# A change to a kernel

A Trainium2 kernel in raw Bass. Each change is traced through the code before it is run; then its result is given, and at the end why.

## The inputs

From the reference program:

~~~python
D_MODEL = 2048
BATCH = 1
SEQ = 512
DEPTH = 1
CHUNK = 64
HEAD_DIM = 64
EPS = 1e-6
MASK_VALUE = -1e30
A_Q_HEADS = 16
A_KV_HEADS = 4
A_GROUP = A_Q_HEADS // A_KV_HEADS
A_WINDOW = 128
A_WINDOW_CHUNKS = A_WINDOW // CHUNK
ROPE_THETA = 500000.0
ROT_DIM = HEAD_DIM // 4
B_HEADS = 16
B_LEFT_CHUNKS = 8
B_BAND = (B_LEFT_CHUNKS + 1) * CHUNK
REL_MIN = -(CHUNK - 1)
REL_MAX = 256
N_REL = REL_MAX - REL_MIN + 1
A_Q_W = A_Q_HEADS * HEAD_DIM
A_KV_W = A_KV_HEADS * HEAD_DIM
B_W = B_HEADS * HEAD_DIM
IN_W = A_Q_W + 2 * A_KV_W + 3 * B_W + 2 * D_MODEL
PEER_HEADS = 8
PEER_KEYS = 128
PEER_EXPERTS = PEER_KEYS * PEER_KEYS
PEER_QDIM = 256
PEER_HALF = PEER_QDIM // 2
PEER_TOPK = 16
TOKEN_BLOCK = 128
kernel_name = "hybrid_swa_sink_chunkrel_peer"
_drawn_inputs = setup_inputs
def setup_inputs(seed: int = 0) -> dict:
    key = jax.random.key(seed)
    ks = jax.random.split(key, 20)
    f32 = jnp.float32
    nrm = lambda k, shape, sc: jax.random.normal(k, shape, f32) * sc
    L = DEPTH
    return {
        'x': nrm(ks[0], (BATCH, SEQ, D_MODEL), 1.0),
        'norm1_gain': 1.0 + nrm(ks[1], (L, D_MODEL), 0.02),
        'w_in': nrm(ks[2], (L, D_MODEL, IN_W), D_MODEL ** -0.5),
        'b_gate': nrm(ks[3], (L, 2 * D_MODEL), 0.02),
        'q_norm_a': 1.0 + nrm(ks[4], (L, HEAD_DIM), 0.02),
        'k_norm_a': 1.0 + nrm(ks[5], (L, HEAD_DIM), 0.02),
        'attn_sinks': nrm(ks[6], (L, A_Q_HEADS), 0.5),
        'q_norm_b': 1.0 + nrm(ks[7], (L, HEAD_DIM), 0.02),
        'k_norm_b': 1.0 + nrm(ks[8], (L, HEAD_DIM), 0.02),
        'rel_bias': nrm(ks[9], (L, B_HEADS, N_REL), 0.1),
        'w_branch_a': nrm(ks[10], (L, A_Q_W, D_MODEL), A_Q_W ** -0.5),
        'w_branch_b': nrm(ks[11], (L, B_W, D_MODEL), B_W ** -0.5),
        'w_out': nrm(ks[12], (L, D_MODEL, D_MODEL), D_MODEL ** -0.5),
        'norm2_gain': 1.0 + nrm(ks[13], (L, D_MODEL), 0.02),
        'peer_w_query': nrm(ks[14], (L, D_MODEL, PEER_HEADS * PEER_QDIM), D_MODEL ** -0.5),
        'peer_sub_keys1': nrm(ks[15], (L, PEER_HEADS, PEER_KEYS, PEER_HALF), PEER_HALF ** -0.5),
        'peer_sub_keys2': nrm(ks[16], (L, PEER_HEADS, PEER_KEYS, PEER_HALF), PEER_HALF ** -0.5),
        'peer_down': nrm(ks[17], (L, PEER_EXPERTS, D_MODEL), D_MODEL ** -0.5),
        'peer_up': nrm(ks[18], (L, PEER_EXPERTS, D_MODEL), PEER_HEADS ** -0.5),
    }
def setup_inputs(seed=0):
    import zlib
    import numpy as np
    out = dict(_drawn_inputs(seed))
    spreads = {}
    factors = {'norm1_gain': 4.901,
     'b_gate': 8.0,
     'q_norm_a': 8.0,
     'k_norm_a': 7.778,
     'attn_sinks': 8.0,
     'q_norm_b': 8.0,
     'k_norm_b': 8.0,
     'rel_bias': 3.658,
     'norm2_gain': 8.0}
    for name, (base, spread) in spreads.items():
        noise = np.random.default_rng([zlib.crc32(name.encode()), seed]).standard_normal(out[name].shape)
        drawn = base * np.exp(spread * noise) if base else spread * noise
        out[name] = __import__('jax').numpy.asarray(drawn.astype(out[name].dtype))
    for name, factor in factors.items():
        out[name] = (out[name] * factor).astype(out[name].dtype)
    return out
~~~

## The kernel

This version passes the check below. Parts that the changes do not touch are left out, as marked.

~~~python
import numpy as np
import concourse.bass as bass
from concourse import mybir
from contextlib import ExitStack
D = 2048
S = 512
P = 128
CT = D // P
TT = S // P
HD = 64
EPS = 1e-6
A_PAIRS = 8
B_PAIRS = 8
A_QW, A_KVW, B_W = 1024, 256, 1024
N_GATE = 2 * CT
HEADS = 8
TOPK = 16
KEYS = 128
EXPERT_TILES = 128
# ... lines 20 to 26 left out
B_QUERY = B_OUT + 16
B_DOWN = B_QUERY + 16
B_UP = B_DOWN + EXPERT_TILES
N_BLOCKS = B_UP + 4 * GROUPS
XT = 32
TD = S - P - XT
# ... lines 33 to 48 stand in the diff
TURN_X = PAIRS
DOT_X = TURN_X + 1
ADD_X = DOT_X + NX
ADD_3 = ADD_X + NX
N_ITEMS = ADD_3 + PAIRS
T_ACT = T_GATES + (ADD_X - 1 - FIRST_ROWS) * 3 // 4 + 1
ITEM_TILE = [T_GATES + (i - FIRST_ROWS) * 3 // 4 if i < ADD_X else T_ACT + 1 + (i - ADD_X) * 25 // 32
             for i in range(FIRST_ROWS, N_ITEMS)]
tile_of = lambda i: ITEM_TILE[i - FIRST_ROWS]
# ... lines 58 to 63 stand in the diff
MAIN, AUX, SC, TR, YB = 0, 2, 3, 5, 7
KS, GB, PROD, SCR, SUMS, SPREAD, ROWS = 2, 2, 3, 3, 6, 7, 4
F32, F32R, U32 = mybir.dt.float32, mybir.dt.float32r, mybir.dt.uint32
# ... lines 67 to 73 stand in the diff
def repeat(eng, n, body, first=0):
    body(first)
    if n - first == 2:
# ... lines 77 to 80 left out
def build(nc, x_t, w_stream, small, keys_t, rel_ext, consts, down_rows, up_rows, out):
    ctx = ExitStack()
    with ctx:
        sem = lambda name: ctx.enter_context(nc.semaphore(name))
        K = 1024
        BASE = 16512
        def at(name, kb, cols, dt=F32):
            return nc.alloc_sbuf_tensor_at(name, [P, cols], dt, offset=BASE + int(kb * K))
# ... lines 89 to 92 left out
        ident, head_ones, rot_t, ones = (cst[:, 128 * k:128 * k + 128] for k in range(4))
        mask_a = at("mask_a", 51, 256)
        iota = at("iota", 52, 128)
        cols = at("cols", 52.5, N_COLS)
        qscaled = at("qscaled", 52.84375, 2)
        xn_hi, xn_lo = at("xn_hi", 53, CT * S, F32R), at("xn_lo", 85, CT * S, F32R)
# ... lines 99 to 105 stand in the diff
        e_hi = [at(f"w_e_hi{s}", kb, 2048, F32R) for s, kb in enumerate((16, 32, 24))]
        rows = [at(f"expert_rows{s}", 53 + 8 * s, D) for s in range(SLOTS)]
        sn_hi, sn_lo = at("sn_hi", 85, CT * TD, F32R), at("sn_lo", 117, CT * TD, F32R)
        h_dense = at("h_dense", 149, CT * TD)
# ... lines 110 to 118 stand in the diff
        x_raw = at("x_raw", 117, CT * S)
        y_all = at("y_all", 117, CT * S)
        mix_hi, mix_lo = at("mix_hi", 117, CT * S, F32R), at("mix_lo", 149, CT * S, F32R)
        hn_hi, hn_lo = at("hn_hi", 85, CT * S, F32R), at("hn_lo", 117, CT * S, F32R)
        q_st, k_st, q_at, k_at = (at(n, 149 + 2 * k, S) for k, n in enumerate(["q_st", "k_st", "q_at", "k_at"]))
        v_raw, v_st, v_at = (at(n, 157 + 2 * k, S) for k, n in enumerate(["v_raw", "v_st", "v_at"]))
        g_raw = [at(f"g_raw{s}", 163 + 2 * s, S) for s in range(3)]
        sq, var, rst, newt = (at(n, 169 + 2 * k, S) for k, n in enumerate(["sq", "var", "rst", "newt"]))
# ... lines 127 to 129 left out
        bias, sc, pt = (at(n, 189 + 4 * k, 2 * S)[:, :].rearrange("p (h c) -> p h c", h=2)
# ... lines 131 to 146 left out
        idx3, idx3_f, acts = at("idx3", 206.75, PAIRS, U32), at("idx3_f", 207.25, PAIRS), at("acts", 198, PAIRS + NX)
        fold = at("fold", 52.875, XT)
        idx_2, idx_x, gate_x = at("idx_2", 197, PAIRS, U32), at("idx_x", 197.5, NX, U32), at("gate_x", 197.75, NX)
        root_3, root_x = at("root_3", 198.75, 1), at("root_x", 198.8125, 1)
        gate_3 = at("gate_3", 204.5, PAIRS)
        of_extra = slice(P - XT, P)
        i1_all, i2_all, tv_all = (at(n, 181 + 2 * k, S) for k, n in enumerate(["i1_all", "i2_all", "tv_all"]))
        spent = at("spent", 187, 4 * TOPK * TOPK)
        tk_v, tk_i, cand = at("tk_v", 203.5, 128), at("tk_i", 204, 128, U32), at("cand", 204.5, 4 * N_CAND)
# ... lines 156 to 169 stand in the diff
        gel_dram = nc.dram_tensor("gel_dram", [GROUPS, P, 4 * TD], F32).ap()
# ... lines 171 to 177 stand in the diff
        s_ext = sem("rel_ext_spread")
        raw_in = [sem(f"raw_in{s}") for s in range(2)]
        hi_ready, lo_ready = sem("w_hi_ready"), sem("w_lo_ready")
# ... lines 181 to 211 left out
        h_in, h3_in = sem("h_dense_in"), sem("h_sparse_in")
        acc3_sb, acc3_tr, h3_done = sem("sparse_sum_sb"), sem("sparse_sum_turned"), sem("sparse_h_done")
# ... lines 214 to 223 stand in the diff
        block = ctx.enter_context(nc.Block())
        def raw_count(base, j, i, per=4):
# ... lines 226 to 228 left out
        def slot_of(g):
            return 0 if g == 0 else (g + 1) % 2
# ... lines 231 to 237 left out
        def _(sp):
# ... lines 239 to 252 left out
            def load(i):
                for s in range(2):
                    need(sp, hi_ready, 2 * i + s - 1)
                    need(sp, lo_ready, 2 * i + s - 1)
                    src = w_stream[2 * i + s] if isinstance(i, int) else w_stream[bass.ds(2 * i + s, 1)].rearrange("a p c -> (a p) c")
                    sp.dma_start(raw[s][:, :], src).then_inc(raw_in[s], 16)
            repeat(sp, B_DOWN // 2, load, 1)
            def load_experts(j):
                b = B_DOWN + j
                if j < 2:
                    sp.wait_ge(hi_ready, b - 1)
                    sp.wait_ge(lo_ready, b - 1)
                else:
                    sp.wait_ge(quarters, 4 * max(B_DOWN, b - 3))
                sp.dma_start(e_raw[j % 4][:, :], w_stream[b]).then_inc(expert_in[j % 4], 16)
# ... lines 268 to 271 left out
            sp.dma_start(by_chunk(out)[:, :, TD:S], by_chunk(h_sparse[:, :])).then_inc(s_out, 16)
            for f in range(CT):
                sp.wait_ge(acc_done, CT * (GROUPS - 1) + f + 1)
                sp.dma_start(out[:, S * f:S * f + TD], h_dense[:, TD * f:TD * (f + 1)]).then_inc(s_out, 16)
            sp.wait_ge(s_out, 16 * CT + 16)
        @block.gpsimd
        def _(pool):
            def split(i):
                for s in range(1 if isinstance(i, int) and i == 0 else 0, 2):
                    pool.wait_ge(hi_ready, 2 * i + s + 1)
                    nc.gpsimd.tensor_tensor(wlo[s][:, :], raw[s][:, :], whi[s][:, :].bitcast(F32),
                                            ALU.subtract).then_inc(lo_ready, 1)
            def low(j):
                b = B_DOWN + j
# ... lines 286 to 291 stand in the diff
                elif item >= SLOTS:
                    pool.wait_ge(row_used, used_after(item - SLOTS))
            def gather(item):
# ... lines 295 to 302 left out
                if item < TURN_X:
                    table, index = down_rows, idx3[:, item:item + 1]
                elif item < ADD_X:
                    table, index = down_rows, idx_x[:, item - DOT_X:item - DOT_X + 1]
                elif item < ADD_3:
                    table, index = up_rows, idx_x[:, item - ADD_X:item - ADD_X + 1]
                else:
                    table, index = up_rows, idx3[:, item - ADD_3:item - ADD_3 + 1]
                nc.gpsimd.indirect_dma_start(rows[slot][:, :], None, table,
                                             bass.IndirectOffsetOnAxis(index, 0)).then_inc(row_in[slot], 16)
            pool.wait_ge(lo_ready, 1)
            split(0)
            with pool.Fori(1, B_DOWN // 2) as i:
                split(i)
# ... lines 317 to 323 stand in the diff
                    pool.wait_ge(slo_ready, CT)
                used = SLOTS * sum(u + 1 <= t for u in FIRST_USED)
                used += sum(u + 1 <= t for u in ITEM_TILE)
                while t >= 1 and issued < min(used + SLOTS, N_ITEMS):
                    if issued == EARLY_PAIRS:
# ... lines 329 to 334 stand in the diff
                s = (base + j) % 2
                b = base + j + per * i
                act.wait_ge(raw_in[s], raw_count(base, j, i, per))
                need(act, quarters, 4 * (b - 1))
                nc.scalar.activation(whi[s][:, :], raw[s][:, :], ACT.Copy).then_inc(hi_ready, 1)
            def take(b, s, dst):
                act.wait_ge(quarters, 4 * b + 4)
                nc.scalar.activation(dst, ps[:, MAIN + s, :], ACT.Copy).then_inc(tile_out, 1)
            def square(b, src):
                act.wait_ge(tile_out, b + 1)
                nc.scalar.activation(sq[:, :], src, ACT.Square).then_inc(sq_ready, 1)
# ... lines 346 to 350 left out
            def take_v(t, dst):
                act.wait_ge(vt_ready, t + 1)
                nc.scalar.activation(dst, ps[:, AUX, :], ACT.Copy).then_inc(v_sb, 1)
# ... lines 354 to 365 left out
            def exps(kind, i, a):
                n = keys_of(kind, i) * P
                act.wait_ge(s_sm, 4 * a + i + 1)
                for hf in range(2):
                    e = nc.scalar.activation(sc[:, hf, 0:n], sc[:, hf, 0:n], ACT.Exp, bias=negm[:, hf:hf + 1],
                                             accum_out=sums[:, 2 * hf:2 * hf + 1])
                if kind == "A":
                    for hf in range(2):
                        e = nc.scalar.activation(sums[:, 2 * hf + 1:2 * hf + 2], cols[:, bass.ds(C_SINK + 2 * a + hf, 1)], ACT.Exp,
                                                 bias=negm[:, hf:hf + 1])
# ... lines 376 to 389 left out
            for k in range(4):
# ... lines 391 to 393 left out
                for c in range(4 * k, 4 * k + 4):
                    nc.scalar.activation(xn_hi[:, S * c:S * (c + 1)], x_raw[:, S * c:S * (c + 1)], ACT.Identity,
                                         scale=cols[:, C_G1 + c:C_G1 + c + 1]).then_inc(xhi_ready, 1)
# ... lines 397 to 416 left out
            take(3, 1, v_raw[:, :])
            hi(B_ATT_A, 0)
# ... lines 419 to 424 stand in the diff
                              rel_ext[heads].rearrange("h (o c) -> h o c", o=1).to_broadcast([4, P, 640])).then_inc(s_ext, 16)
            def pair_a(i, n0):
# ... lines 427 to 451 left out
                probs_out("A", 2, a)
                exps("A", 3, a)
# ... lines 454 to 459 stand in the diff
            pair_a(0, 1)
            pair_a(0, 2)
            with act.Fori(0, 5) as i:
                pair_a(i, 3)
            def pair_b(i, n0, kind):
# ... lines 465 to 487 left out
                square(b + 1, k_st[:, :])
                probs_out(kind, 2, a)
# ... lines 490 to 495 stand in the diff
                probs_out(kind, 3, a)
                take(b + 2, 1, v_raw[:, :])
# ... lines 498 to 503 stand in the diff
            take_gate(B_EPI - 1, 0, 0, 28, 14)
            hi(B_EPI, 1)
# ... lines 506 to 568 left out
            def queries(i):
                for f in range(4):
# ... lines 571 to 582 left out
                    if isinstance(t, int) and t == 2:
                        act.wait_ge(x_turned, 1)
                        for c in range(4):
                            nc.scalar.activation(hn_x[0:XT, 512 * c:512 * (c + 1)], ps[0:XT, ROWS + c, :],
                                                 ACT.Copy).then_inc(x_sb, 1)
# ... lines 588 to 594 left out
            def peer_hi(j):
                b = B_DOWN + j
                act.wait_ge(expert_in[j % 4], 16 * (j // 4 + 1))
                act.wait_ge(quarters, 4 * (b - 2 if j > 1 else B_DOWN - 1))
                nc.scalar.activation(e_hi[j % 3][:, :], e_raw[j % 4][:, :], ACT.Copy).then_inc(hi_ready, 1)
            def scaled_hi(c):
                act.wait_ge(h_scaled, c + 1)
                act.wait_ge(quarters, 4 * (B_DOWN - 1) + (TD * (c + 1) - 1) // (4 * S) + 1)
                nc.scalar.activation(sn_hi[:, TD * c:TD * (c + 1)], h[:, S * c:S * c + TD], ACT.Identity,
                                     scale=cols[:, C_G2 + c:C_G2 + c + 1]).then_inc(shi_ready, 1)
# ... lines 605 to 608 left out
            key_out(CT - 2)
            peer_hi(1)
            for c in range(CT):
# ... lines 612 to 641 stand in the diff
            def gel_copy(n, e):
                s = slot_of(n // 4)
                act.wait_ge(up_in[s], 32 * loads_of(n // 4))
                need(act, a_lo, n)
                nc.scalar.activation(ps[:, PROD, 0:TD], gel_in[s][:, TD * e:TD * (e + 1)], ACT.Copy).then_inc(gel_ready, 1)
            def down(t):
                g, e = t // 4, t % 4
                act.wait_ge(quarters, 4 * (B_DOWN + t) + 4)
# ... lines 650 to 656 left out
            def copies_of_extra():
                act.wait_ge(tk_done, 1)
                act.wait_ge(idx2_ready, 1)
                for r in range(COPIES):
                    to, part = slice(XT * r, XT * (r + 1)), slice(NX * r, NX * (r + 1))
                    of_two = slice(P * (SPARSE - 1) + NX * r, P * (SPARSE - 1) + NX * (r + 1))
                    act.dma_start(idx_x[to, :], idx_2[of_extra, part]).then_inc(idx_x_in, 16)
                    act.dma_start(gate_x[to, :], tv_all[of_extra, of_two]).then_inc(gate_x_in, 16)
                    act.dma_start(root_x[to, :], root2[of_extra, SPARSE - 1:SPARSE]).then_inc(root_x_in, 16)
            def extra_rows():
                act.wait_ge(row_used, PAIRS)
                act.wait_ge(row_in[TURN_X % SLOTS], 16 * (TURN_X // SLOTS + 1))
                for c in range(4):
                    nc.scalar.activation(ps[:, ROWS + c, :], rows[TURN_X % SLOTS][:, 512 * c:512 * (c + 1)],
                                         ACT.Copy).then_inc(x_ready, 1)
            for t in range(EXPERT_TILES):
# ... lines 673 to 684 stand in the diff
                if t == T_ACT:
# ... lines 686 to 698 stand in the diff
                if T_FIRST < t <= T_FIRST + 4:
                    c = t - T_FIRST - 1
                    act.dma_start(h_dense[:, 4 * TD * c:4 * TD * (c + 1)], h_dense_dram[c]).then_inc(h_in, 16)
# ... lines 702 to 705 left out
            def up(i):
                for gg in range(2):
# ... lines 708 to 715 left out
                    for q in range(4):
                        if EXPERT_TILES + 4 * g + q == T_SUM_X:
                            act.wait_ge(row_used, used_after(ADD_3 - 1))
                            for c in range(4):
                                nc.scalar.activation(acc_x[:, 512 * c:512 * (c + 1)], ps[:, ROWS + c, :],
                                                     ACT.Copy).then_inc(acc_x_sb, 1)
# ... lines 722 to 730 left out
                        if EXPERT_TILES + 4 * g + q == T_SPARSE_OUT - 2:
                            act.wait_ge(row_used, used_after(N_ITEMS - 1))
                            for c in range(4):
                                nc.scalar.activation(rows[0][:, 512 * c:512 * (c + 1)], ps[:, ROWS + c, :],
                                                     ACT.Copy).then_inc(acc3_sb, 1)
# ... lines 736 to 738 left out
        def _(v):
# ... lines 740 to 753 left out
            def rope(t, src, dst):
                v.wait_ge(rot_ready, t + 1)
                vec.tensor_tensor(rope_t[:, :], ps[:, AUX, :], sin[:, :], ALU.mult)
                vec.tensor_tensor(dst, src, cos[:, :], ALU.mult)
# ... lines 758 to 763 stand in the diff
            for k in range(4):
                v.wait_ge(s_x[k], 16)
                for c in range(4 * k, 4 * k + 4):
                    v.wait_ge(xhi_ready, c + 1)
                    vec.scalar_tensor_tensor(out=xn_lo[:, S * c:S * (c + 1)], in0=x_raw[:, S * c:S * (c + 1)],
                                             scalar=cols[:, C_G1 + c:C_G1 + c + 1],
                                             in1=xn_hi[:, S * c:S * (c + 1)].bitcast(F32),
                                             op0=ALU.mult, op1=ALU.subtract).then_inc(xlo_ready, 1)
                for c in {0: range(4), 1: range(4, 8), 2: (), 3: range(8, CT)}[k]:
# ... lines 773 to 775 left out
                    else:
                        vec.tensor_tensor(sq[:, :], sq[:, :], x_sq[c % 4][:, :], ALU.add).then_inc(sq_acc, 1)
                    v.drain()
            v.wait_ge(s_const, 80)
            for k, c in enumerate((C_QA, C_QB)):
                vec.tensor_scalar(qscaled[:, k:k + 1], cols[:, c:c + 1], HD ** -0.5, None, ALU.mult).then_inc(qs_ready, 1)
            vec.tensor_scalar(neg_sink[:, :], cols[:, C_SINK:C_SINK + 16], -1.0, None, ALU.mult)
            v.wait_ge(x_log, 1)
            vec.tensor_scalar(eps_x[:, :], ps[:, AUX, :], EPS / D, EPS * EPS, ALU.mult, ALU.add).then_inc(eps_ready, 1)
# ... lines 785 to 817 left out
            def step(kind, i, a):
# ... lines 819 to 821 left out
                both = lambda line: line.rearrange("p (o c) -> p o c", o=1)
# ... lines 823 to 906 left out
            def branches(i):
                twice = rstd_x[:, :].rearrange("p (o t) -> p o t", o=1).to_broadcast([P, 2, S])
                for f in range(4):
                    v.wait_ge(gin[f], 16 * i + 16)
                    both = g_in[f][:, :].rearrange("p (g t) -> p g t", g=2)
# ... lines 912 to 918 left out
                for f in range(4):
                    t = 4 * i + f
                    r = f % 2
                    bank = 4 * (f // 2) + r
# ... lines 923 to 1024 left out
            def top_of_heads(lo, hi, pr):
                v.wait_ge(sall, 4 * pr + 4)
                rows_ = [16 * KEYS * blk + 2 * KEYS * (2 * pr + hd) + KEYS * half
# ... lines 1028 to 1072 left out
            def sparse_indices(first, last):
                part = slice(first, last)
# ... lines 1075 to 1082 left out
            def dot(item):
                if item == DOT_X:
                    v.wait_ge(x_ready, 4)
                col = item if item < PAIRS else PAIRS + item - DOT_X
                row = row_of(item)
                vec.scalar_tensor_tensor(out=row, in0=row, scalar=1.0, in1=by_row, op0=ALU.mult, op1=ALU.mult,
                                         accum_out=acts[:, col:col + 1]).then_inc(row_used, 1)
            def add_row(item):
# ... lines 1091 to 1093 left out
                row = row_of(item)
# ... lines 1095 to 1107 left out
            sparse = slice(P * SPARSE, P * SPARSE + P)
# ... lines 1109 to 1144 left out
            vec.tensor_copy(sum_ps, per_head(tv_all)[:, :, 0])
            v.drain()
            vec.tensor_tensor(per_head(tv_all), per_head(tv_all), one_each(sum_ps), ALU.subtract).then_inc(tv_sub, 1)
            dot(16)
            v.wait_ge(tv_exp, 1)
            vec.reduce_sum(tv_sum[:, :], per_head(tv_all), AX)
            v.drain()
            vec.reciprocal(tv_rec[:, :], tv_sum[:, :])
            v.drain()
# ... lines 1154 to 1187 stand in the diff
                                  ALU.subtract).then_inc(a_lo, 1)
            def sparse_acts():
# ... lines 1190 to 1192 left out
                vec.tensor_scalar(acts[:, PAIRS:], acts[:, PAIRS:], root_x[:, :], None, ALU.mult)
                vec.tensor_scalar(acts[:, 0:PAIRS], acts[:, 0:PAIRS], root_3[:, :], None, ALU.mult).then_inc(pre3_ready, 1)
                v.wait_ge(gelu3_ready, 1)
# ... lines 1196 to 1206 stand in the diff
                if 0 <= k < 4:
                    product(k, k)
# ... lines 1209 to 1211 left out
            def add_dense(g, f):
# ... lines 1213 to 1216 left out
                vec.tensor_tensor(hf, ps[:, (CT * g + f + 2) % 3, 0:TD], hf, ALU.add).then_inc(acc_done, 1)
            def add_sparse():
                v.wait_ge(h3_in, 16)
                by_chunk = h_sparse[:, :].rearrange("p (c t) -> p c t", c=CT)
                for k in range(4):
                    v.wait_ge(acc3_tr, k + 1)
                    part = by_chunk[:, 4 * k:4 * k + 4, XT:SPT]
                    vec.tensor_tensor(part, ps[:, ROWS + k, :].rearrange("p (c t) -> p c t", c=4), part,
                                      ALU.add).then_inc(h3_done, 1)
                v.wait_ge(fold_mm, 1)
                part = by_chunk[:, :, 0:XT]
                vec.tensor_tensor(part, ps[:, ROWS, :].rearrange("p (c t) -> p c t", c=CT), part, ALU.add).then_inc(h3_done, 1)
# ... lines 1229 to 1271 left out
        def _(pe):
            mm = nc.tensor.matmul
            def stream(b, s, tiles, extras=None, before=None, width=S):
# ... lines 1275 to 1277 left out
                extras = extras or {}
# ... lines 1279 to 1416 left out
            def key_scores(t, r):
                pe.wait_ge(qsb_ready, t + 1)
                need(pe, sall, t)
                for i in range(TT):
                    m = mm(ps[:, KS, P * i:P * (i + 1)], q_sb[r][:, P * i:P * (i + 1)],
                           keys[:, bass.ds(KEYS * t, KEYS)], start=True, stop=True)
                m.then_inc(ks_mm, 1)
            def turn_extra():
                pe.wait_ge(rstd_h_ready, 1)
                for c in range(CT):
                    tok = slice(S * c + TD, S * c + TD + XT)
# ... lines 1428 to 1431 left out
            def turn_sparse():
                pe.wait_ge(x_sb, 4)
                for c in range(CT):
                    tok = slice(S * c + P * SPARSE, S * c + S)
# ... lines 1436 to 1451 left out
            queries(0)
            with pe.Fori(1, 3) as i:
# ... lines 1454 to 1490 stand in the diff
                    m = nc.tensor.transpose(ps[:, ROWS + c // 4, P * (c % 4):P * (c % 4) + P],
                                            rows[0][:, P * c:P * (c + 1)], ident)
                    if c % 4 == 3:
                        m.then_inc(acc3_tr, 1)
            def fold_extra():
                pe.wait_ge(fold_in, 16)
                pe.wait_ge(h3_done, 1)
                for c in range(CT):
                    m = mm(ps[:, ROWS, XT * c:XT * (c + 1)], acc_x[:, P * c:P * (c + 1)], fold[:, :], start=True, stop=True)
                m.then_inc(fold_mm, 1)
            for g in range(GROUPS):
                rhs = [(hi_[:, :], lo_[:, :]) for hi_, lo_ in zip(act_hi[g % 2], act_lo[g % 2])]
                pe.wait_ge(a_lo, 4 * g + 4)
                for q in range(4):
                    t = 4 * g + q
                    extras = {24: [turn_sum]} if EXPERT_TILES + t == T_SPARSE_OUT else None
                    if EXPERT_TILES + t == T_SPARSE_OUT + 1:
                        extras = {24: [fold_extra]}
                    free = lambda n: (acc_done, n - 2) if n > 2 else (down_out, EXPERT_TILES) if n else None
                    stream(B_UP + t, t % 2, [((n + 2) % 3, free(n), rhs) for n in range(4 * t, 4 * t + 4)],
                           extras, width=TD)
# ... lines 1512 to 1533 left out
        for part in (0, rot // 2):
# ... lines 1535 to 1538 left out
def lay_out(a):
# ... lines 1540 to 1548 left out
    gate = [(ga if g % 2 == 0 else gb) + g // 2 for g in range(N_GATE)]
# ... lines 1550 to 1555 left out
    for b, src in enumerate(order):
# ... lines 1557 to 1562 left out
    w[B_DOWN:B_UP] = a["peer_down"][0].reshape(EXPERT_TILES, KEYS, CT, P).transpose(0, 3, 2, 1).reshape(-1, P, 2048)
    up = a["peer_up"][0].reshape(GROUPS, 4, KEYS, 4, 4, P)
    w[B_UP:] = up.transpose(0, 3, 2, 4, 1, 5).reshape(-1, P, 2048)
    small = np.zeros((P, N_COLS), np.float32)
    small[:, C_G1:C_G1 + CT] = a["norm1_gain"][0].reshape(CT, P).T
    small[:, C_G2:C_G2 + CT] = a["norm2_gain"][0].reshape(CT, P).T
    small[:, C_BG:C_BG + N_GATE] = a["b_gate"][0].reshape(2, CT, P).transpose(2, 1, 0).reshape(P, N_GATE)
    for c, name in ((C_QA, "q_norm_a"), (C_KA, "k_norm_a"), (C_QB, "q_norm_b"), (C_KB, "k_norm_b")):
# ... lines 1571 to 1576 stand in the diff
    out = dict(x_t=x_t, w_stream=w, small=small, keys_t=keys_t, rel_ext=ext, consts=shape_constants(),
               down_rows=a["peer_down"][0], up_rows=a["peer_up"][0])
    return {k: np.ascontiguousarray(v) for k, v in out.items()}
def kernel(**inputs):
    import concourse.bacc as bacc
    from concourse.bass_utils import run_bass_kernel_spmd
    arrays = lay_out({k: np.asarray(v) for k, v in inputs.items()})
# ... lines 1584 to 1589 left out
~~~

## The check

Each version is built for the chip and then run in the instruction-level simulator with its race detector on. The run must end, and the outputs must be finite and agree with the reference within bounds. A version can fail by a data race, a semaphore race, a deadlock, NaN or inf, wrong values, a read of memory that it has not written, or a refusal by the build. The simulator fills memory that was never written with NaN and refuses most reads of bytes that still belong to an earlier tile.

## Change 1, to the kernel above

~~~diff
--- before.py
+++ after.py
@@ -33,16 +33,12 @@
 SPARSE = TT - 1
 SPT = P + XT
 COPIES = P // XT
-GT = 32
-GATE_GROUPS = TD // GT
-N_GATES = TD // 4
 PAIRS = HEADS * TOPK
 NX = PAIRS // COPIES
 SLOTS = 4
 T_EXP = 14
-T_TURN = 17
+T_COPY = 19
 T_GATES = 20
-GATE_TILE = [T_GATES + 5 * n // 6 for n in range(N_GATES)]
 EARLY_PAIRS = 6 * TOPK
 FIRST_ROWS = 24
 FIRST_USED = [5, 9, 11, 14, 16, 18]
@@ -58,6 +54,15 @@
 T_FIRST = 112
 T_SUM_X = tile_of(ADD_3 - 1) + 1
 T_SPARSE_OUT = tile_of(N_ITEMS - 1) + 3
+UNITS = [(h, b) for h in range(HEADS) for b in range(SPARSE)]
+SCATTERS = [(h, b, k) for h, b in UNITS for k in range(TOPK)]
+SLOW, FAST = 2, 6
+ZEROINGS = 11
+UNIT_TILE = {u: T_GATES + 2 * n // 3 for n, u in enumerate(UNITS[SPARSE:])}
+T_LOW = max(UNIT_TILE.values()) + 3
+SCATTER_TILE = [T_GATES + n // SLOW if n < SLOW * (T_LOW - T_GATES) else T_LOW + (n - SLOW * (T_LOW - T_GATES)) // FAST
+                for n in range(len(SCATTERS))]
+T_LOW_END = SCATTER_TILE[-1] + 3
 CAND_ROWS = [(0, 1, 16), (1, 3, 8), (4, 4, 3), (8, 8, 1)]
 CAND_START = [16 * 0] + [16 + 8 * k for k in range(3)] + [40 + 3 * k for k in range(4)] + [52 + k for k in range(8)]
 N_CAND = 60
@@ -67,7 +72,7 @@
 ACT = mybir.ActivationFunctionType
 ALU = mybir.AluOpType
 AX = mybir.AxisListType.X
-C_G1, C_G2, C_BG, C_QA, C_KA, C_QB, C_KB, C_SINK, C_EPS, N_COLS = 0, 16, 32, 64, 65, 66, 67, 68, 84, 85
+C_G1, C_G2, C_BG, C_QA, C_KA, C_QB, C_KB, C_SINK, C_EPS, C_TOK, N_COLS = 0, 16, 32, 64, 65, 66, 67, 68, 84, 85, 88
 def need(eng, sem, value):
     if not (isinstance(value, int) and value <= 0):
         eng.wait_ge(sem, value)
@@ -99,7 +104,8 @@
         y_hi, y_lo = at("y_hi", 53, CT * S, F32R), at("y_lo", 85, CT * S, F32R)
         h = at("h", 53, CT * S)
         s_all = at("s_all", 149, TT * 16 * KEYS)
-        gate_buf = at("gate_buf", 149, KEYS * GT)
+        scat_idx, scat_f = at("scat_idx", 165, PAIRS * SPARSE, U32), at("scat_f", 166.5, PAIRS * SPARSE)
+        merged, others_sum, same = at("merged", 168, PAIRS * SPARSE), at("others_sum", 169.5, PAIRS * SPARSE), at("same", 149, TOPK * PAIRS)
         e_home = [("w_e0", 0), ("w_e1", 8), ("w_e2", 109), ("w_e3", 40)]
         e_raw = [at(f"{n}_raw", kb, 2048) for n, kb in e_home]
         e_lo = [at(f"{n}_lo", kb, 2048, F32R) for n, kb in e_home]
@@ -110,9 +116,6 @@
         h_sparse = at("h_sparse", 129, CT * SPT)
         acc_x = at("acc_x", 97, D)
         hn_x = at("hn_x", 181, D)
-        oh2 = [at(f"oh2_{s}", 165 + 2 * s, 512) for s in range(2)]
-        g_oh = [at(f"g_oh_{s}", 169 + 4 * s, 512) for s in range(2)]
-        g_first = at("g_first", 177, 512)
         act_hi = [[at(f"act_hi{s}_{e}", kb + 1.5 * e, TD, F32R) for e in range(4)] for s, kb in enumerate((173, 85))]
         act_lo = [[at(f"act_lo{s}_{e}", kb, TD, F32R) for e, kb in enumerate(homes)]
                   for s, homes in enumerate(((179, 187, 188.5, 205), (91, 92.5, 94, 95.5)))]
@@ -156,14 +159,13 @@
         top_p, st_f, w_sb = at("top_p", 205.5, 64, U32), at("st_f", 205.75, 64), at("w_sb", 206, 64)
         lines = cst[:, 256:288]
         tv_sum, tv_rec = at("tv_sum", 206.5, 32), at("tv_rec", 206.625, 32)
-        gt = at("gt", 187, TD)
-        i1_t, i2_t = at("i1_t", 199, TD), at("i2_t", 201, TD)
         gel_in = [at("gel_in0", 181, 4 * TD), at("gel_in1", 117, 4 * TD)]
         g_exp = [at("g_exp0", 199, 4 * TD), at("g_exp1", 123, 4 * TD)]
         ps = ctx.enter_context(nc.psum_tensor("ps", [P, 8, 512], F32))
         v2_ps, d_ps, tk_f = ps[:, SCR, 0:64], ps[:, SCR, 64:128], ps[:, SCR, 128:256]
         p_f, pk, b_f = (ps[:, SCR, 256 + 64 * k:320 + 64 * k] for k in range(3))
         top_s, top_u, top_1 = pk.bitcast(U32), ps[:, SCR, 448:512].bitcast(U32), pk.bitcast(U32)
+        scat_ps = ps[:, GB, 0:PAIRS * SPARSE]
         by_row = ps[:, ROWS:ROWS + 4, :].rearrange("p b c -> p (b c)")
         bias_skew = nc.dram_tensor("bias_skew", [16, P * 640], F32).ap()
         gate_dram = nc.dram_tensor("gate_dram", [N_GATE, P, S], F32).ap()
@@ -171,7 +173,8 @@
         h_dense_dram = nc.dram_tensor("h_dense_dram", [4, P, 4 * TD], F32).ap()
         h_sparse_dram = nc.dram_tensor("h_sparse_dram", [P, CT * SPT], F32).ap()
         hn_x_dram = nc.dram_tensor("hn_x_dram", [P, D], F32).ap()
-        g_dram = nc.dram_tensor("g_dram", [GATE_GROUPS, P, KEYS * GT], F32).ap()
+        g_dram = nc.dram_tensor("g_dram", [KEYS * KEYS * TD, 1], F32).ap()
+        g_rows = g_dram.rearrange("(p n) o -> p (n o)", p=P)
         s_x = [sem(f"x_in{k}") for k in range(4)]
         warm = sem("scratch_cleared")
         s_cols, s_const = sem("columns_in"), sem("consts_in")
@@ -214,10 +217,10 @@
         keys_in, qsb_ready, ks_mm, sall = sem("keys_in"), sem("query_sb"), sem("key_scores_mm"), sem("key_scores")
         lines_in = sem("candidate_lines_in")
         gel_out = [sem(f"gelu_stored{s}") for s in range(2)]
-        tv_sub, tv_exp, tk_done, tk_tr = sem("top_shifted"), sem("top_exp"), sem("topk_done"), sem("topk_transposed")
+        tv_sub, tv_exp, tk_done = sem("top_shifted"), sem("top_exp"), sem("topk_done")
         root_ready = sem("h_rstd_columns")
-        gthi_ready, idx_ready = sem("gate_hi_ready"), sem("indices_ready")
-        oh_ready, g_mm, g_sb, g_dma = sem("one_hots"), sem("gates_mm"), sem("gates_sb"), sem("gates_stored")
+        blank, zeroed = sem("blank_ready"), sem("gates_zeroed")
+        scat_ready, scattered = sem("scatter_ready"), [sem(f"gates_scattered{b}") for b in range(SPARSE)]
         up_in = [sem(f"up_in{s}") for s in range(2)]
         gel_ready, a_mul, a_hi, a_lo = sem("gelu_in_psum"), sem("act_product"), sem("act_hi_ready"), sem("act_lo_ready")
         acc_done, s_out = sem("acc_done"), sem("out_stored")
@@ -286,6 +289,17 @@
                 pool.wait_ge(hi_ready, b + 1)
                 nc.gpsimd.tensor_tensor(e_lo[j % 4][:, :], e_raw[j % 4][:, :], e_hi[j % 3][:, :].bitcast(F32),
                                         ALU.subtract).then_inc(lo_ready, 1)
+            def scatter(h, b, k):
+                if (h, b, k) == (0, 0, 0):
+                    pool.wait_ge(zeroed, 16 * ZEROINGS)
+                if k == 0:
+                    pool.wait_ge(scat_ready, 1 if h == 0 else 2 + UNITS.index((h, b)) - SPARSE)
+                    if h > 0:
+                        pool.wait_ge(scattered[b], 16 * TOPK * h)
+                rows_, c = min(P, TD - P * b), PAIRS * b + TOPK * h + k
+                gate = (merged if h > 0 else tv_all)[0:rows_, c:c + 1]
+                nc.gpsimd.indirect_dma_start(g_dram, bass.IndirectOffsetOnAxis(scat_idx[0:rows_, c:c + 1], 0), gate,
+                                             None).then_inc(scattered[b], 16)
             def row_free(item):
                 if item >= SLOTS and item - SLOTS == TURN_X:
                     pool.wait_ge(x_ready, 4)
@@ -317,7 +331,9 @@
             low(0)
             issued = 0
             for t in range(2 * EXPERT_TILES):
-                if t + 1 < 2 * EXPERT_TILES:
+                if t + 1 < 2 * EXPERT_TILES and not T_LOW <= t + 1 < T_LOW_END:
+                    if t + 1 == T_LOW_END:
+                        pool.wait_ge(lo_ready, B_DOWN + T_LOW_END)
                     low(t + 1)
                 if t == 1:
                     pool.wait_ge(idx3_ready, 1)
@@ -329,6 +345,9 @@
                         pool.wait_ge(idx3_ready, 2)
                     gather(issued)
                     issued += 1
+                for unit, tile in zip(SCATTERS, SCATTER_TILE):
+                    if tile == t:
+                        scatter(*unit)
         @block.scalar
         def _(act):
             def hi(base, j, i=0, per=4):
@@ -419,6 +438,10 @@
             rsqrt_guess(2)
             take_v(0, va[0][:, :])
             take(4, 0, v_raw[:, :])
+            def zero_gates(part):
+                blank_row = bias.rearrange("p h c -> p (h c)").rearrange("p (o c) -> p o c", o=1).to_broadcast([P, 4, 1024])
+                act.dma_start(g_rows[:, bass.ds(4096 * part, 4096)].rearrange("p (o c) -> p o c", o=4),
+                              blank_row).then_inc(zeroed, 16)
             def spread_bias(part):
                 heads = slice(4 * part, 4 * part + 4)
                 act.dma_start(bias_skew[heads].rearrange("h (p c) -> h p c", c=640),
@@ -454,6 +477,9 @@
                 probs("A", 3, a)
                 if isinstance(n, int):
                     spread_bias(2 * (n - 1) + 1)
+                else:
+                    zero_gates(2 * i)
+                    zero_gates(2 * i + 1)
                 probs_out("A", 3, a)
                 take_gate(b + 2, 1, 1, 3 * n - 2, n - 1)
                 hi(b0, 4, i)
@@ -490,6 +516,7 @@
                 exps(kind, 3, a)
                 if kind == "A":
                     act.wait_ge(s_ext, 64)
+                    act.wait_ge(zeroed, 16 * ZEROINGS)
                 for hf in range(2):
                     load_bias(2 * (a - 7) + hf, hf)
                 probs(kind, 3, a)
@@ -498,6 +525,7 @@
                 hi(b0, 4, i)
                 rsqrt_guess(11 + 2 * (n - 8))
                 take_v(2 + n - 8, v_st[:, :])
+            zero_gates(ZEROINGS - 1)
             pair_b(0, 8, "A")
             with act.Fori(0, 7) as i:
                 pair_b(i, 9, "B")
@@ -612,30 +640,11 @@
                 scaled_hi(c)
             query_out(CT - 1, 1)
             key_out(CT - 1)
-            def store_gates(g):
-                act.wait_ge(g_sb, 8 * g + 8)
-                act.dma_start(g_dram[g], gate_buf[:, :]).then_inc(g_dma, 16)
-            quad = lambda t: t.rearrange("p (t k) -> p t k", t=4)
-            in_group = lambda q: gate_buf[:, :].rearrange("p (k t) -> p t k", t=GT)[:, 4 * q:4 * q + 4, :]
-            def gates_out(n):
-                g, q = n // 8, n % 8
-                if q == 1:
-                    act.wait_ge(g_sb, 8 * g + 1)
-                    if g > 0:
-                        act.wait_ge(g_dma, 16 * g)
-                    nc.scalar.activation(in_group(0), quad(g_first[:, :]), ACT.Copy)
-                act.wait_ge(g_mm, n + 1)
-                nc.scalar.activation(quad(g_first[:, :]) if q == 0 else in_group(q), quad(ps[:, GB, :]),
-                                     ACT.Copy).then_inc(g_sb, 1)
-                if q == 7:
-                    store_gates(g)
-            g_view = g_dram.rearrange("g p (k c) -> p g k c", c=4 * GT)
             def load_group(g):
                 s = slot_of(g)
                 act.wait_ge(gel_out[g % 2], 16 * (g // 2 + 1))
                 act.dma_start(gel_in[s][:, :], gel_dram[g]).then_inc(up_in[s], 16)
-                act.dma_start(g_exp[s][:, :].rearrange("p (g c) -> p g c", g=GATE_GROUPS),
-                              g_view[:, :, bass.ds(g, 1), :].rearrange("p g k c -> p (g k) c")).then_inc(up_in[s], 16)
+                act.dma_start(g_exp[s][:, :], g_rows[:, 4 * TD * g:4 * TD * (g + 1)]).then_inc(up_in[s], 16)
             def act_high(n, s, e):
                 act.wait_ge(a_mul, n + 1)
                 nc.scalar.activation(act_hi[s][e][:, :], ps[:, PROD, 0:TD], ACT.Copy).then_inc(a_hi, 1)
@@ -673,12 +682,9 @@
                 if t == T_EXP:
                     act.wait_ge(tv_sub, 1)
                     nc.scalar.activation(tv_all[:, :], tv_all[:, :], ACT.Exp).then_inc(tv_exp, 1)
-                if t == T_TURN + 1:
-                    act.wait_ge(tk_tr, 1)
-                    nc.scalar.activation(gt[:, :], ps[:, GB, 0:TD], ACT.Copy).then_inc(gthi_ready, 1)
                 if T_FIRST + 3 < t <= T_FIRST + 7:
                     act_high(t - T_FIRST - 4, 0, t - T_FIRST - 4)
-                if t == T_TURN + 2:
+                if t == T_COPY:
                     copies_of_extra()
                 if t == tile_of(TURN_X) + 1:
                     extra_rows()
@@ -686,13 +692,10 @@
                     act.wait_ge(pre3_ready, 1)
                     nc.scalar.activation(acts[:, :], acts[:, :], ACT.Gelu).then_inc(gelu3_ready, 1)
                 peer_hi(t + 2)
-                for n in range(N_GATES):
-                    if GATE_TILE[n] == t:
-                        gates_out(n)
                 down(t)
                 if t == T_FIRST:
-                    act.wait_ge(g_dma, 16 * GATE_GROUPS)
-                    act.wait_ge(idx_ready, 2)
+                    for b in range(SPARSE):
+                        act.wait_ge(scattered[b], 16 * PAIRS)
                     act.wait_ge(gate_x_in, 16 * COPIES)
                     act.wait_ge(root_x_in, 16 * COPIES)
                     load_group(0)
@@ -758,6 +761,7 @@
                 v.drain()
                 vec.tensor_tensor(dst, dst, rope_t[:, :], ALU.add).then_inc(rope_done, 1)
             vec.memset(negm[:, :], 0.0).then_inc(warm, 1)
+            vec.memset(bias, 0.0).then_inc(blank, 1)
             v.wait_ge(hi_ready, 1)
             vec.tensor_tensor(wlo[0][:, :], raw[0][:, :], whi[0][:, :].bitcast(F32), ALU.subtract).then_inc(lo_ready, 1)
             v.wait_ge(s_cols, 16)
@@ -1154,34 +1158,41 @@
             vec.tensor_copy(sum_ps, tv_rec[:, :])
             v.drain()
             vec.tensor_tensor(per_head(tv_all), per_head(tv_all), one_each(sum_ps), ALU.mult).then_inc(tk_done, 1)
-            for j in range(17, 20):
+            both = slice(0, PAIRS * SPARSE)
+            by_block = lambda t: t[:, both].rearrange("p (b c) -> p b c", b=SPARSE)
+            token = cols[:, C_TOK:C_TOK + SPARSE].rearrange("p (b o) -> p b o", o=1).to_broadcast([P, SPARSE, PAIRS])
+            vec.scalar_tensor_tensor(out=by_block(scat_f), in0=by_block(i1_all), scalar=float(TD), in1=token,
+                                     op0=ALU.mult, op1=ALU.add)
+            v.drain()
+            vec.scalar_tensor_tensor(out=scat_f[:, :], in0=i2_all[:, both], scalar=float(KEYS * TD), in1=scat_f[:, :],
+                                     op0=ALU.mult, op1=ALU.add)
+            v.drain()
+            vec.tensor_copy(scat_ps, scat_f[:, :])
+            vec.tensor_copy(scat_idx[:, :], scat_f[:, :]).then_inc(scat_ready, 1)
+            vec.tensor_copy(gate_3[:, :], tv_all[:, sparse])
+            for j in range(17, FIRST_ROWS):
                 dot(j)
             v.drain()
-            vec.tensor_copy(gate_3[:, :], tv_all[:, sparse])
-            v.wait_ge(tk_tr, 3)
-            vec.tensor_copy(i1_t[:, :], ps[:, GB + 1, 0:TD])
-            vec.tensor_copy(i2_t[:, :], ps[:, GB, 0:TD]).then_inc(idx_ready, 1)
-            v.wait_ge(gthi_ready, 1)
-            v.drain()
-            key_line = ps[:, GB + 1, 0:KEYS]
-            vec.tensor_copy(key_line, iota[:, :])
-            for j in range(20, FIRST_ROWS):
-                dot(j)
-            v.drain()
-            def one_hots(n):
-                r = n % 2
-                need(v, g_mm, n - 1)
-                for t in range(4):
-                    tok = slice(4 * n + t, 4 * n + t + 1)
-                    vec.tensor_scalar(oh2[r][:, KEYS * t:KEYS * (t + 1)], key_line, i2_t[:, tok], None, ALU.is_equal)
-                    e = vec.tensor_scalar(g_oh[r][:, KEYS * t:KEYS * (t + 1)], key_line, i1_t[:, tok], gt[:, tok],
-                                          ALU.is_equal, ALU.mult)
-                e.then_inc(oh_ready, 1)
+            def merge(h, b):
+                row, mine = slice(PAIRS * b, PAIRS * b + TOPK * h), slice(PAIRS * b + TOPK * h, PAIRS * b + TOPK * h + TOPK)
+                for c in range(mine.start, mine.stop):
+                    at_c = PAIRS * (c - mine.start)
+                    vec.scalar_tensor_tensor(out=same[:, at_c:at_c + TOPK * h], in0=scat_ps[:, row], scalar=scat_f[:, c:c + 1],
+                                             in1=tv_all[:, row], op0=ALU.is_equal, op1=ALU.mult,
+                                             accum_out=others_sum[:, c:c + 1])
+                v.drain()
+                vec.tensor_tensor(merged[:, mine], tv_all[:, mine], others_sum[:, mine], ALU.add).then_inc(scat_ready, 1)
+            def low_of_tile(j):
+                b = B_DOWN + j
+                v.wait_ge(hi_ready, b + 1)
+                if j == T_LOW:
+                    v.wait_ge(lo_ready, b)
+                vec.tensor_tensor(e_lo[j % 4][:, :], e_raw[j % 4][:, :], e_hi[j % 3][:, :].bitcast(F32),
+                                  ALU.subtract).then_inc(lo_ready, 1)
             def product(n, e):
                 v.wait_ge(gel_ready, n + 1)
-                act_ = ps[:, PROD, 0:TD].rearrange("p (g t) -> p g t", g=GATE_GROUPS)
-                vec.tensor_tensor(act_, act_, g_exp[slot_of(n // 4)][:, :].rearrange("p (g k t) -> p g k t", k=4, t=GT)[:, :, e, :],
-                                  ALU.mult).then_inc(a_mul, 1)
+                act_ = ps[:, PROD, 0:TD]
+                vec.tensor_tensor(act_, act_, g_exp[slot_of(n // 4)][:, TD * e:TD * (e + 1)], ALU.mult).then_inc(a_mul, 1)
             def low(n, s, e):
                 v.wait_ge(a_hi, n + 1)
                 vec.tensor_tensor(act_lo[s][e][:, :], ps[:, PROD, 0:TD], act_hi[s][e][:, :].bitcast(F32),
@@ -1196,11 +1207,11 @@
                 vec.tensor_tensor(acts[:, PAIRS:], acts[:, PAIRS:], gate_x[:, :], ALU.mult)
                 vec.tensor_tensor(acts[:, 0:PAIRS], acts[:, 0:PAIRS], gate_3[:, :], ALU.mult)
             for t in range(T_GATES, EXPERT_TILES):
-                for n in range(N_GATES):
-                    if GATE_TILE[n] == t:
-                        one_hots(n)
-                        if n == N_GATES - 1:
-                            vec.memset(tv_sum[:, :], 0.0).then_inc(idx_ready, 1)
+                if T_LOW <= t + 2 < T_LOW_END:
+                    low_of_tile(t + 2)
+                for unit in UNITS[SPARSE:]:
+                    if UNIT_TILE[unit] == t:
+                        merge(*unit)
                 k = t - T_FIRST - 3
                 if 0 < k <= 4:
                     low(k - 1, 0, k - 1)
@@ -1454,37 +1465,10 @@
                 queries(i)
             queries(3)
             scaled = operand(sn_hi, sn_lo, w=TD)
-            def turn_topk(src, bank):
-                for i in range(SPARSE):
-                    m = nc.tensor.transpose(ps[:, bank, P * i:P * (i + 1)], src[:, P * i:P * (i + 1)], ident)
-                m.then_inc(tk_tr, 1)
-            def turn_values_and_i1():
-                pe.wait_ge(tk_done, 1)
-                turn_topk(tv_all, GB)
-                turn_topk(i1_all, GB + 1)
-            def turn_i2():
-                pe.wait_ge(gthi_ready, 1)
-                turn_topk(i2_all, GB)
-            def gates(n):
-                r = n % 2
-                pe.wait_ge(oh_ready, n + 1)
-                need(pe, g_sb, n)
-                for t in range(4):
-                    m = mm(ps[:, GB, KEYS * t:KEYS * (t + 1)], oh2[r][:, KEYS * t:KEYS * (t + 1)],
-                           g_oh[r][:, KEYS * t:KEYS * (t + 1)], start=True, stop=True)
-                m.then_inc(g_mm, 1)
             for t in range(EXPERT_TILES):
-                extras = {12 + 24 * k: [lambda n=n: gates(n)]
-                          for k, n in enumerate(n for n in range(N_GATES) if GATE_TILE[n] == t)}
-                if t == 0:
-                    extras = {6: [lambda: key_scores(CT - 1, 1)]}
-                if t == T_TURN:
-                    extras = {24: [turn_values_and_i1]}
-                if t == T_TURN + 1:
-                    extras = {24: [turn_i2]}
+                extras = {6: [lambda: key_scores(CT - 1, 1)]} if t == 0 else None
                 stream(B_DOWN + t, t % 2, [(MAIN + t % 2, (down_out, t - 1), scaled)], extras,
                        before=(lambda c: (slo_ready, c + 1)) if t == 0 else None, width=TD)
-            pe.wait_ge(g_sb, N_GATES)
             def turn_sum():
                 pe.wait_ge(acc3_sb, 4)
                 for c in range(CT):
@@ -1571,6 +1555,7 @@
         small[:, c] = np.concatenate([a[name][0], a[name][0]])
     small[:, C_SINK:C_SINK + 16] = a["attn_sinks"][0].reshape(2, 2, 4).transpose(0, 2, 1).reshape(1, 16)
     small[:, C_EPS] = EPS
+    small[:, C_TOK:C_TOK + SPARSE] = np.arange(P)[:, None] + P * np.arange(SPARSE)[None, :]
     keys_t = np.stack([a["peer_sub_keys1"][0], a["peer_sub_keys2"][0]], 1).transpose(3, 0, 1, 2).reshape(P, 16 * KEYS)
     rb = a["rel_bias"][0][:, ::-1]
     ext = np.concatenate([np.repeat(rb[:, :1], 511 - 256, 1), rb, np.repeat(rb[:, -1:], 640 - 255 - rb.shape[1], 1)], 1)
~~~

### Trace

**Step 1. The hunks in order.**
1. Constants: the one-hot gate constants go; `UNITS`, `SCATTERS`, `UNIT_TILE`, `T_LOW`, `SCATTER_TILE`, `T_LOW_END`, `ZEROINGS = 11` arrive, and `T_COPY = 19` replaces `T_TURN + 2`.
2. `C_TOK = 85`, `N_COLS` 85 to 88.
3. SBUF: `scat_idx`, `scat_f`, `merged`, `others_sum`, `same` replace `gate_buf`, `oh2`, `g_oh`, `g_first`, `gt`, `i1_t`, `i2_t`. `scat_ps` sits in bank 2.
4. `g_dram` becomes [KEYS*KEYS*TD, 1] with view `g_rows`.
5. Semaphores: seven go; `blank`, `zeroed`, `scat_ready` and three `scattered` arrive.
6. Pool: `scatter`, and no `low` for tiles 36 to 96.
7. Scalar: `zero_gates`, new `load_group`, waits at `T_FIRST`.
8. Vector: `bias` memset, indices, `merge`, `low_of_tile`, plain `product`.
9. PE: transposes, gate matmuls and the `g_sb` wait go.
10. Host: token columns.

**Step 2. Constants.** TD = 512 − 128 − 32 = 352. `UNITS` has 24 entries, 21 of them merged, at tiles 20 + 2n//3, last 33. So `T_LOW` = 36. There are 384 scatters: n = 0 to 31 on tiles 20 to 35, then six per tile, n = 383 on 36 + 351//6 = 94. `T_LOW_END` = 97. Zeroing covers 11 × 4096 = 45056 = 128 × 352 columns per row, exactly the row of `g_rows`.

**Step 3. Columns.** `cols` starts at 52.5 KiB = 53760 and takes 88 × 4 = 352 bytes, ending at 54112. `qscaled` at 52.84375 KiB = 54112. They touch without overlap, and `fold` at 54144 is clear.

**Step 4. Is `bias` zero when `zero_gates` reads it?** No line waits on `blank`. The memset is followed on Vector by several `v.drain()` calls, and `exps` makes Scalar execute `act.wait_ge(s_sm, ...)` on later Vector work before `zero_gates(2 * i)`. That orders the memset. The source repeats 1024 columns four times; the Trainium skill's DMA page allows a source to repeat. The placement lines 127 to 146 that could alias 189 to 193 KiB are partly left out.

**Step 5. Number of zeroings.** The first two `pair_a` calls have integer `n`; the loop gives i = 0 to 4, hence parts 0 to 9. `zero_gates(ZEROINGS - 1)` adds part 10. The highest column is 45055. The total 176 is awaited by Pool before scatter (0,0,0) and by Scalar before `load_bias` overwrites `bias`. Only the full total is awaited, so shared completions do no harm.

**Step 6. Index values.** `scat_f` = i1·352 + token, then + i2·45056. The maximum for a scattered element is 127·45056 + 127·352 + 351 = 5767167, below 2^24, so fp32 is exact. Row p = i2 and offset i1·352 + token match `g_rows[:, 4 * TD * g:...]` and `TD * e`; experts are i1·128 + i2, with i2 on partitions, as `peer_down` is laid out. Block 2 uses min(128, 96) = 96 rows, so the last token is 351.

**Step 7. Do duplicates between heads lose a sum?** Within a head the top pairs are distinct. For h > 0 `merge` adds every earlier head's `tv_all` entry whose index equals its own. Three colliding heads give the last writer all three values. Pool waits `scattered[b]` for 16·16·h before head h of that block, so the last writer truly writes last.

**Step 8. `scat_ready`.** The copy to `scat_idx` makes it 1. Unit (1,0) has index 3 and waits 2 + 3 − 3 = 2, the first merge. Unit (7,2) waits 22 = 1 + 21. For h = 0, `tv_all` was multiplied before two drains and the increment.

**Step 9. Vector legality and hazards in `merge`.** One tensor input is PSUM (`scat_ps`), the other SBUF, which the Trainium skill's PSUM page permits. The `scat_ps` copy is followed by dots 17 to 23 and `v.drain()`. `same` uses 16 strips of at most 112 columns in 8 KiB. A drain separates `others_sum` from its reader.

**Step 10. Bank 2.** `key_scores` uses it up to tile 0; Vector has waited `sall` before the top-k. The first up stream writes bank 2 with `free(0)` = None. The removed `g_sb` wait no longer matters, since `pe.wait_ge(a_lo, 4)` follows Vector work at tiles past 112, well after the last merge.

**Step 11. Reused SBUF.** `h_dense` is 22 KiB at 149, to 171, and covers `same` and all four new 1.5 KiB arrays. `gel_in0` covers `i1_all`, `i2_all` and most of `tv_all`. Both loads come after Scalar's `scattered[b]` waits of 16·128 = 2048 per block. Those completions depend on the last merge, so Vector's reads, including `gate_3`, have ended; `gate_x_in` closes the other DMA reader. `g_exp0` at 199 gets the same protection in place of `idx_ready`.

**Step 12. `lo_ready` handover.** Pool lows through tile 35 give B_DOWN + 36; Vector's j = 36 waits for B_DOWN + 36. Vector ends with j = 96 at t = 94, and Pool at t = 96 waits for B_DOWN + 97. Each count is met by one increment order. The in-place `e_raw`/`e_lo` read follows `hi_ready`, which follows the load.

**Step 13. A cycle?** At Vector t = 34, tile 36's high half needs Scalar t = 34 and PE tile 33, whose low is Pool's at t = 32. A middle trip, t = 60: low of 62 needs PE tile 59, lowered at Vector t = 57. Pool's scatters wait on merges no later than tile 33 and on DMAs. Gathers for an item at tile T are issued near T − 2 and wait for dots near T − 3. Dots 17 to 23 lost their PE wait; gather 23 is issued at t = 16 and needs dot 19 only. Scalar's `extra_rows` at tile 99 comes after Vector's last low. No cycle appears.

**Step 14. Scatters in flight together.** Sixteen scatters of a unit, and other blocks, overlap in time on `g_dram`. Their actual addresses are distinct by step 6 and step 7. A detector that took the whole table as each destination would object; no printed line shows this.

**Step 15. Weighing.** No ordering or value fault follows from the printed lines. The riskiest new access is the concurrent scatter into `g_dram`, closed by distinct indices and `pool.wait_ge(scattered[b], 16 * TOPK * h)`. What remains is the detector's view of it and hidden aliases of `bias`. The forecast is a pass.

Verdict before the run: it passes the check (chance of passing: 73 in 100).

### Result

The version passed the check.

## Why change 1 passed

A near version failed with a data race:

~~~text
RaceCondition: Single-core race (core 0)
WRITE(same_70) without proper synchronization with prior op WRITE(same_70) which is DVE instruction #1529, but this WRITE is only synchronized with DVE instructions through #1528.
[cut]
~~~

From that version to this one:

~~~diff
--- before.py
+++ after.py
@@ -106,5 +106,5 @@
         s_all = at("s_all", 149, TT * 16 * KEYS)
         scat_idx, scat_f = at("scat_idx", 165, PAIRS * SPARSE, U32), at("scat_f", 166.5, PAIRS * SPARSE)
-        merged, others_sum, same = at("merged", 168, PAIRS * SPARSE), at("others_sum", 169.5, PAIRS * SPARSE), at("same", 171, PAIRS)
+        merged, others_sum, same = at("merged", 168, PAIRS * SPARSE), at("others_sum", 169.5, PAIRS * SPARSE), at("same", 149, TOPK * PAIRS)
         e_home = [("w_e0", 0), ("w_e1", 8), ("w_e2", 109), ("w_e3", 40)]
         e_raw = [at(f"{n}_raw", kb, 2048) for n, kb in e_home]
@@ -1177,5 +1177,6 @@
                 row, mine = slice(PAIRS * b, PAIRS * b + TOPK * h), slice(PAIRS * b + TOPK * h, PAIRS * b + TOPK * h + TOPK)
                 for c in range(mine.start, mine.stop):
-                    vec.scalar_tensor_tensor(out=same[:, 0:TOPK * h], in0=scat_ps[:, row], scalar=scat_f[:, c:c + 1],
+                    at_c = PAIRS * (c - mine.start)
+                    vec.scalar_tensor_tensor(out=same[:, at_c:at_c + TOPK * h], in0=scat_ps[:, row], scalar=scat_f[:, c:c + 1],
                                              in1=tv_all[:, row], op0=ALU.is_equal, op1=ALU.mult,
                                              accum_out=others_sum[:, c:c + 1])
~~~

The most fragile place was the scratch output of `merge`. Each unit issues sixteen `scalar_tensor_tensor` instructions on Vector with no drain between them. In the near version all sixteen write `same[:, 0:TOPK * h]`, so each overwrites its predecessor's columns. The message reports a write of `same_70` after a prior write of `same_70` by DVE instruction #1529, synchronized only through #1528. The pair is likely two neighbouring values of `c`; the message does not name them.

The rule comes from the message: issue order on Vector does not order two overlapping writes for the detector. The Vector page measures stale same-engine reads after writes, and does not treat this write pair.

The passing version sets `at_c = PAIRS * (c - mine.start)`, so strip k starts at column 128k and is at most 112 wide. The last ends at 15·128 + 112 = 2032, inside the 2048 columns. A later unit reuses the strips, but `v.drain()` before the `merged` write stands between them. Placing `same` at 149 with `TOPK * PAIRS` columns gives it 8 KiB, up to 157, clear of `scat_idx` at 165; `h_dense` takes those bytes only after the `scattered[b]` waits. No printed line reads `same`; only `others_sum` is used, in a separate column each time. A chip run of either version is not run.

The trace in hindsight. The forecast was right. Step 9 came nearest: it counted "16 strips of at most 112 columns in 8 KiB", correctly, but never asked whether the sixteen writes could overlap, and used the drain only for `others_sum`, not for strip reuse by the next unit. Step 15 named the scatters as the riskiest access instead.

Step 13 is false in "gather 23 is issued at t=16": at t = 16 `used` is 16, so the limit is 20; at t = 17 it is 20, the limit is 24, and item 23 goes out then. It does need dot 19. The same step is also false in "Dots 17 to 23 lost their PE wait": in the removed lines dots 17 to 19 stood before `v.wait_ge(tk_tr, 3)`, so only dots 20 to 23 lost it.

Step 4 rested on the unprinted writer of `s_sm` and on unprinted aliases of `bias`. The result settles that, and the doubt of step 14, for the simulator.

To carry over. When back-to-back Vector instructions each produce a throwaway main output beside an accumulator, check that those outputs land in disjoint columns, and that a wait covering the earlier write or an explicit drain precedes any reuse of the columns.
